# A change to a kernel

A Trainium2 kernel in Tile. Each change is traced through the code before it is run; then its result is given, and at the end why.

## The inputs

From the reference program:

~~~python
D_MODEL = 1024
BATCH = 1
SEQ = 2048
DEPTH = 1
DEC_BATCH = 8
DEC_SEQ = 8
PAST_LEN = 2048
PAGE_SIZE = 128
HEAD_DIM = 64
MIX_WIDTH = D_MODEL
A_W = MIX_WIDTH // 2
B_W = MIX_WIDTH - A_W
H_ATTN = A_W // HEAD_DIM
H_RWKV = B_W // HEAD_DIM
BRANCHES = ((128, 1), (512, 4), (2048, 16))
MAX_WINDOW = 2048
MAX_DIL = 16
Q_BLOCK = 128
NUM_BUCKETS = 32
MAX_DISTANCE = 2048
LORA_W = 64
LORA_A = 64
LORA_G = 160
N_SHIFT = 3 * B_W + LORA_W + LORA_A + LORA_G
N_IN = 3 * A_W + N_SHIFT
D_FF = 4 * D_MODEL
RMS_EPS = 1e-6
GN_EPS = 64e-5
NEG_INF = -1e30
kernel_name = 'hybrid_dilated_attn_rwkv7_step'
f32 = jnp.float32
_drawn_inputs = setup_inputs
def setup_inputs(seed: int = 0) -> dict:
    key = jax.random.key(seed)
    ks = jax.random.split(key, 32)
    L = DEPTH
    lw = min(MAX_WINDOW, PAST_LEN)
    nrm = lambda kk, shape, s: jax.random.normal(kk, shape, f32) * s
    return {
        'x_prompt': nrm(ks[0], (BATCH, SEQ, D_MODEL), 1.0),
        'x_sample': nrm(ks[1], (DEC_BATCH, DEC_SEQ, D_MODEL), 1.0),
        'cache_k_win': nrm(ks[2], (L, DEC_BATCH, lw, H_ATTN, HEAD_DIM), 1.0),
        'cache_v_win': nrm(ks[3], (L, DEC_BATCH, lw, H_ATTN, HEAD_DIM), 1.0),
        'state_wkv': nrm(ks[4], (L, DEC_BATCH, H_RWKV, HEAD_DIM, HEAD_DIM), 0.3),
        'state_shift': nrm(ks[5], (L, DEC_BATCH, N_SHIFT), 1.0),
        'bias_table': nrm(ks[6], (NUM_BUCKETS, H_ATTN), 0.5),
        'ln1_g': 1.0 + nrm(ks[7], (L, D_MODEL), 0.02),
        'w_in': nrm(ks[8], (L, D_MODEL, N_IN), D_MODEL ** -0.5),
        'q_norm_g': 1.0 + nrm(ks[9], (L, HEAD_DIM), 0.02),
        'k_norm_g': 1.0 + nrm(ks[10], (L, HEAD_DIM), 0.02),
        'mu_shift': jax.random.uniform(ks[11], (L, N_SHIFT), f32),
        'w0': jax.random.uniform(ks[12], (L, B_W), f32, -6.0, 1.0),
        'w_lora2': nrm(ks[13], (L, LORA_W, B_W), 0.1),
        'a0': nrm(ks[14], (L, B_W), 0.5),
        'a_lora2': nrm(ks[15], (L, LORA_A, B_W), 0.1),
        'g_lora2': nrm(ks[16], (L, LORA_G, B_W), LORA_G ** -0.5),
        'k_k': 0.85 + nrm(ks[17], (L, B_W), 0.05),
        'k_a': 1.0 + nrm(ks[18], (L, B_W), 0.05),
        'r_k': nrm(ks[19], (L, H_RWKV, HEAD_DIM), 0.1),
        'lnx_g': 1.0 + nrm(ks[20], (L, B_W), 0.02),
        'lnx_b': nrm(ks[21], (L, B_W), 0.02),
        'w_out': nrm(ks[22], (L, D_MODEL, D_MODEL), D_MODEL ** -0.5),
        'ln2_g': 1.0 + nrm(ks[23], (L, D_MODEL), 0.02),
        'w_mlp1': nrm(ks[24], (L, D_MODEL, D_FF), D_MODEL ** -0.5),
        'w_mlp2': nrm(ks[25], (L, D_FF, D_MODEL), D_FF ** -0.5),
    }
def setup_inputs(seed=0):
    import zlib
    import numpy as np
    out = dict(_drawn_inputs(seed))
    spreads = {}
    factors = {'q_norm_g': 154.715,
     'lnx_g': 21.77,
     'lnx_b': 23.059,
     'ln2_g': 9.632,
     'bias_table': 7.164,
     'r_k': 5.125}
    for name, (base, spread) in spreads.items():
        noise = np.random.default_rng([zlib.crc32(name.encode()), seed]).standard_normal(out[name].shape)
        drawn = base * np.exp(spread * noise) if base else spread * noise
        out[name] = __import__('jax').numpy.asarray(drawn.astype(out[name].dtype))
    for name, factor in factors.items():
        out[name] = (out[name] * factor).astype(out[name].dtype)
    return out
~~~

## The kernel

This version passes the check below. Parts that the changes do not touch are left out, as marked.

~~~python
from contextlib import ExitStack
import math
import numpy as np
import concourse.bass as bass
import concourse.tile as tile
from concourse import mybir
F32 = mybir.dt.float32
F32R = mybir.dt.float32r
AF = mybir.ActivationFunctionType
ALU = mybir.AluOpType
AX = mybir.AxisListType
PSUM = bass.MemoryType.PSUM
DRAM = bass.MemoryType.DRAM
P = 128
D = 1024
KT = D // P
T = 2048
NS = 64
NG = 4
GT = 512
# ... lines 21 to 29 left out
def host_inputs(inp):
# ... lines 31 to 34 left out
    for g in range(NG):
        cols = xT[:, :, g * GT:(g + 1) * GT]
        if g == 0:
            cols = np.concatenate([cols, xT[:, :, T:]], 2)
        out[f"xg{g}"] = f(cols)
    w = inp["w_in"][0]
    wr = np.zeros((15, P, KT, P), np.float32)
    for j in range(15):
        blk = w[:, 1536 + j * P:1536 + (j + 1) * P]
        wr[j, :, :, :blk.shape[1]] = blk.reshape(KT, P, -1).transpose(1, 0, 2)
    out["wr"] = wr
# ... lines 46 to 64 left out
    out["ident"] = np.eye(P, dtype=np.float32)
# ... lines 66 to 76 left out
    for ty in range(2):
# ... lines 78 to 81 left out
    d2 = np.zeros((P, 4, 2, 32), np.float32)
    for g in range(4):
        for ty in range(2):
            for c in range(4):
                d2[:, g, ty, 4 * ty + c] = pp[:, 0] // 8 == 4 * g + c
    out["mcon"] = f(np.concatenate([pp // 32 == np.arange(4), pp % 32 == np.arange(32), pp % 8 == np.arange(8), d2.reshape(P, 256)], 1))
    out["wsel"] = sl
# ... lines 89 to 137 left out
def build(tc, I, O, dbg=None, upto=9):
# ... lines 139 to 142 left out
def _build(ctx, tc, nc, I, O, dbg, upto):
    V, S, PE, G = nc.vector, nc.scalar, nc.tensor, nc.gpsimd
# ... lines 145 to 152 left out
    def pool(**kw):
        if kw.get("space") is not DRAM:
            kw["reuse_waits"] = "tile"
        return tc.tile_pool(**kw)
    const = ctx.enter_context(pool(name="const", bufs=1))
    dram = ctx.enter_context(pool(name="dram", bufs=1, space=DRAM))
    dat = ctx.enter_context(pool(name="dat", bufs=2, space=DRAM))
    ident = const.tile([P, P], F32, name="ident")
# ... lines 161 to 165 left out
    c1 = ph1.enter_context(pool(name="c1", bufs=1))
# ... lines 167 to 182 left out
    rw = ph1.enter_context(pool(name="rw", bufs=1))
    rw2 = ph1.enter_context(pool(name="rw2", bufs=2))
    rw3 = ph1.enter_context(pool(name="rw3", bufs=2))
    drw = ph1.enter_context(pool(name="drw", bufs=2, space=DRAM))
    pms = ph1.enter_context(pool(name="pms", bufs=2, space=PSUM))
    pch = ph1.enter_context(pool(name="pch", bufs=1, space=PSUM))
    prj = ExitStack()
    ppj = prj.enter_context(pool(name="ppj", bufs=3, space=PSUM, side="right"))
    nt = prj.enter_context(pool(name="nt", bufs=1, side="right"))
    wp = prj.enter_context(pool(name="wp", bufs=2, side="right"))
# ... lines 193 to 213 left out
    def sums(g):
# ... lines 215 to 231 left out
        if g == 0:
            nc.sync.dma_start(out=ln1, in_=I["ln1"])
            nc.sync.dma_start(out=ident, in_=I["ident"])
        G.tensor_tensor(rst, ssq, mhalf[:, 0:5], ALU.pow)
    def norm1(g):
# ... lines 237 to 240 left out
        tt(dg, bc(ident, 1, 4), bc(rst[:, 0:4], 2, P), ALU.mult)
        PE.matmul(rb[0], ones, dg.rearrange("p i n -> p (i n)"), start=True, stop=True)
        if g == 0:
            dgs = wp.tile([P, NS], F32, name="dgs", tag="vo")[:NS]
            tsc(dgs, ident[:NS, :NS], rst[:NS, 4:5], None, ALU.mult, ALU.bypass)
            PE.matmul(rb[1][:, :NS], ones[:NS], dgs, start=True, stop=True)
        nh, nl = [], []
        for k in range(KT):
# ... lines 249 to 252 left out
            for b in range(len(rb)):
                c0, c1 = b * 512, min(n, b * 512 + 512)
                stt(xg[:, c0:c1], xg[:, c0:c1], ln1[:, k:k + 1], rb[b][:, :c1 - c0], ALU.mult, ALU.mult)
            split(xg[:, :n], nh[k][:, :n], nl[k][:, :n])
        return nh, nl
    def wpanel(src, m):
        sh = list(src.shape)
        wr = wp.tile(sh, F32, name="wr", tag="wr")
        nc.sync.dma_start(out=wr, in_=src)
        wh = wp.tile(sh, F32R, name="wh", tag="wh", bufs=4)
        wl = wp.tile(sh, F32R, name="wl", tag="wl", bufs=4)
        split(wr[:, :, :m], wh[:, :, :m], wl[:, :, :m])
        return wh, wl
    def rproj(g, j, nh, nl):
        m = 32 if j == 14 else P
        chunks = [(0, 288), (288, 288)] if g == 0 else [(0, 512)]
        pss_ = [pj() for _ in chunks]
        for h in range(2):
            wh, wl = wpanel(I["wr"][j, :, 4 * h:4 * h + 4], m)
            for ps, (c0, n) in zip(pss_, chunks):
                i = 0
                for k in range(4):
                    for a, b in ((wh, nh), (wh, nl), (wl, nh)):
                        PE.matmul(ps[:m, :n], a[:, k, :m], b[h * 4 + k][:, c0:c0 + n], start=(h == 0 and i == 0), stop=(h == 1 and i == 11))
                        i += 1
        dst = wp.tile([P, GT + NS], F32, name="xst", tag="xg", bufs=3)
        for ps, (c0, n) in zip(pss_, chunks):
            np_ = min(c0 + n, GT) - c0
            act(dst[:m, c0:c0 + np_], ps[:m, :np_], AF.Copy, scale=mu1[:m, j:j + 1])
            stt(dst[:m, c0 + 1:c0 + np_], ps[:m, :np_ - 1], mu[:m, j:j + 1], dst[:m, c0 + 1:c0 + np_], ALU.mult, ALU.add)
            stt(dst[:m, c0:c0 + 1], carry[:m, j:j + 1], mu[:m, j:j + 1], dst[:m, c0:c0 + 1], ALU.mult, ALU.add)
            act(carry[:m, j:j + 1], ps[:m, np_ - 1:np_], AF.Copy)
            if c0 + n > GT:
# ... lines 286 to 324 left out
    def prep(st, p, n, r, k, v, sample):
# ... lines 326 to 353 left out
        for ty, rr in ((0, slice(0, 64)), (1, slice(64, 128))):
# ... lines 355 to 358 left out
        yield
# ... lines 360 to 368 left out
        ps = ms()
        for c in range(8):
            o = slice(c * 64, (c + 1) * 64)
            PE.matmul(ps[64:128, o], BK[0:64, p, c, :], L1[0:64, :, 0, c, p, :], start=True, stop=True, tile_position=(0, 64))
            PE.matmul(ps[0:64, o], BK[64:128, p, c, :], L1[64:128, :, 1, c, p, :], start=True, stop=True, tile_position=(64, 0))
        for ty, rr in ((0, slice(64, 128)), (1, slice(0, 64))):
# ... lines 375 to 380 left out
        vt = ms()
        for i in range(n // P):
            PE.transpose(vt[:, i * P:(i + 1) * P], v[:, i * P:(i + 1) * P], ident)
# ... lines 384 to 393 left out
    def bias_vectors():
# ... lines 395 to 405 left out
        for b in range(3):
            nc.sync.dma_start(out=bv1[:, b], in_=by_distance(I["oneh"][:, b], 384)[:8, :384])
            yield
        for h in range(8):
            nc.sync.dma_start(out=bvD[h].rearrange("p b n -> p (b n)"), in_=bc(bv1[h].rearrange("b n -> (b n)"), 0, P))
            yield
        for c in range(0, NSV, 512):
            n = min(512, NSV - c)
            nc.sync.dma_start(out=svD[:, :, c:c + n], in_=bc(by_distance(I["soneh"][:, c:c + n], n)[:8, :n], 1, 8))
            yield
# ... lines 416 to 426 left out
    def core(st, n, sample, g, fill):
# ... lines 428 to 437 left out
        for ty, r0 in ((0, 64), (1, 0)):
# ... lines 439 to 444 left out
        for ty, r0 in ((0, 64), (1, 0)):
            G.memset(L1[r0:r0 + C, 0, ty], 0.0)
        def transposed(c):
            wn = ("yps", "pu")[c // 2 % 2]
            ps = pch.tile([P, 512], F32, name=wn, tag=wn) if c >= 4 else ms()
            for i in range(4):
                PE.transpose(ps[:, i * P:(i + 1) * P], L1[:, 0, i % 2, c + i // 2].rearrange("p a t -> p (a t)"), ident)
# ... lines 452 to 457 left out
        def dprep(c, ci):
            tp = cs_()
            tpv = tp.rearrange("p (a f) -> p a f", a=4)
            for p in range(4):
                PE.transpose(tpv[:, p, :], BK[:, p, c:c + 2, :].rearrange("p c t -> p (c t)"), ident)
# ... lines 463 to 505 left out
        def norm(c, yps):
# ... lines 507 to 512 left out
            yield
            ysq = rw.tile([P, 8, 64], F32, name="ysq", tag="w", bufs=2)
            act(ysq, yc, AF.Square)
            yield
# ... lines 517 to 521 left out
            yield
            yield
            tt(yc, yc, bc(rs, 2, 64), ALU.mult)
            yield
            yt = cs_()
            ytv = yt.rearrange("p (h c t) -> p c h t", h=4, c=4)
            for i in range(4):
                PE.transpose(ytv[:, i], yc[:, 2 * i:2 * i + 2, :].rearrange("p a f -> p (a f)"), ident)
            mo = rw.tile([P, 4, P], F32, name="mo", tag="w", bufs=2)
            yield
# ... lines 532 to 546 left out
        def slot(n):
            for it in pend[:1]:
                if next(it, 0) == 0:
# ... lines 550 to 552 left out
        for c in range(nch):
# ... lines 554 to 558 left out
            for p in range(4):
                for ty, r0 in ((0, 64), (1, 0)):
                    PE.matmul(ua[r0:r0 + C, p], L1[:, 0, ty, c, p], z[:, ty, p], start=True, stop=True, tile_position=(0, r0))
# ... lines 562 to 567 left out
            for p in range(4):
                for ty, r0 in ((0, 0), (1, 64)):
                    PE.matmul(sp[r0:r0 + 64, p], d[:, ty, p], z[:, ty, p], start=True, stop=True, tile_position=(0, r0))
# ... lines 571 to 582 left out
            for ty in range(2):
                for p in range(4):
                    PE.matmul(yps[32 * p:32 * p + 32, c % 4, ty], L1[:, 1, ty, c, p], z[:, ty, p], start=True, stop=True, tile_position=(0, 32 * p))
# ... lines 586 to 595 left out
        at = 0
# ... lines 597 to 601 left out
    def proj(g, nh, nl):
        other = qkv(g, nh, nl) if g else iter(())
        for i, j in enumerate((12, 13, 14, 4, 0, 8, 5, 1, 9, 6, 2, 10, 7, 3, 11)):
            rproj(g, j, nh, nl)
            if g in (1, 2):
                next(bias, None)
            if i in AFTER[g]:
                next(other, None)
            if i == 12 and g + 1 < NG:
                sums(g + 1)
        for _ in other:
# ... lines 613 to 634 left out
    def preps(st, inputs, sample):
        before = iter(())
        for p in range(4):
            t = inputs(p)
            it = prep(st, p, UT, t[:, 0], t[:, 1], t[:, 2], sample)
            next(it)
            for _ in before:
                pass
            before = it
        for _ in before:
# ... lines 645 to 668 left out
    def qkv(g, nh, nl):
# ... lines 670 to 710 left out
        def transposed_out(cp, qn):
# ... lines 712 to 715 left out
            for pp in range(2):
                tp = pj()
                for i in range(4):
                    PE.transpose(tp[:, i * P:(i + 1) * P], qn[i // 2][:, i % 2, pp * P:(pp + 1) * P], ident)
# ... lines 720 to 731 left out
            if g == 0:
                t2 = pj()
                for pp in range(2):
                    PE.transpose(t2[:, pp * NS:(pp + 1) * NS], qn[2][:NS, 0, pp * P:(pp + 1) * P], ident[:NS, :NS])
# ... lines 736 to 741 left out
        for cp in range(6):
            if cp:
                yield
# ... lines 745 to 769 left out
    def pump(it):
        def fill(n):
            for _ in range(n):
                next(it, None)
        return fill
    sums(0)
    nhl = norm1(0)
    mu = cload("mu")
    shift0 = cload("shift0")
    mu1 = c1.tile([P, 15], F32, name="mu1")
    tsc(mu1, mu, -1.0, 1.0, ALU.mult, ALU.add)
    sho = c1.tile([P, 15, 9], F32, name="sho")
    V.memset(sho, 0.0)
    carry = sho[:, :, 8]
    pv = const.tile(list(I["pv"].shape), F32, name="c_pv")
    nc.sync.dma_start(out=pv, in_=I["pv"])
    qkg = cload("qkg")
    blk1 = cload("blk1")
    sel2 = cload("sel2")
    cmask = cload("cmask")
    rmask = c1.tile([P, 256], mybir.dt.bfloat16, name="rmask")
    G.memset(rmask, 1.0)
    G.memset(rmask[:, 0:256:C], 0.0)
    w0h = c1.tile([P, 4], F32, name="w0h")
    tsc(w0h, pv[:, 0, :], 0.5, None, ALU.mult, ALU.bypass)
    a0h = c1.tile([P, 4], F32, name="a0h")
    tsc(a0h, pv[:, 1, :], 0.5, None, ALU.mult, ALU.bypass)
    hkk = c1.tile([P, 4], F32, name="hkk")
    tsc(hkk, pv[:, 2, :], 0.5, None, ALU.mult, ALU.bypass)
    nkk = c1.tile([P, 4], F32, name="nkk")
    tsc(nkk, pv[:, 2, :], -1.0, None, ALU.mult, ALU.bypass)
    hka = c1.tile([P, 4], F32, name="hka")
    tsc(hka, pv[:, 3, :], 0.5, None, ALU.mult, ALU.bypass)
    oka = c1.tile([P, 4], F32, name="oka")
    tsc(oka, pv[:, 3, :], -0.5, 1.0, ALU.mult, ALU.add)
    kkv, rkv_, lxg, lxb = pv[:, 2, :], pv[:, 4, :], pv[:, 5, :], pv[:, 6, :]
    gq = c1.tile([P, 1], F32, name="gq")
    tsc(gq, qkg[:, 0:1], 0.125, None, ALU.mult, ALU.bypass)
    gk = qkg[:, 1:2]
    lwa = c1.tile([P, 512], F32, name="lwa")
    nc.sync.dma_start(out=lwa[0:64], in_=I["lw"])
    nc.sync.dma_start(out=lwa[64:128], in_=I["la"])
    lgh = c1.tile([P, 512], F32R, name="lgh")
    lgl = c1.tile([P, 512], F32R, name="lgl")
    lgt = c1.tile([96, 512], F32R, name="lgt")
    b_ = wp.tile([P, 512], F32, name="lgb", tag="qn", bufs=3)
    nc.sync.dma_start(out=b_, in_=I["lg"][0:128])
    act(lgh, b_, AF.Copy)
    tt(lgl, b_, lgh.bitcast(F32), ALU.subtract)
    b2 = wp.tile([P, 512], F32, name="lgb2", tag="qn", bufs=3)[:32]
    nc.sync.dma_start(out=b2, in_=I["lg"][128:160])
    act(lgt[0:32], b2, AF.Copy)
    act(lgt[32:64], b2, AF.Copy)
    tt(lgt[64:96], b2, lgt[0:32].bitcast(F32), ALU.subtract)
    for d in dt_:
        for ty in range(2):
            rr = slice(ty * 64, ty * 64 + 64)
            G.tensor_copy(d[rr, ty], bc(ident[rr, rr], 1, 4))
    proj(0, *nhl)
    bias = bias_vectors()
    urgent.at, tc.cur_priority = tc.cur_priority, tc.cur_priority + FILL
    with urgent():
        core(sample_unit(), UT, True, -1, lambda n: None)
    z = zt[core.count % NZ]
    G.memset(z[0:64, 0], 0.0)
    G.memset(z[64:128, 1], 0.0)
    for g in range(NG):
        for u in (2 * g, 2 * g + 1):
            with urgent():
                core(unit(u), UT, False, u, lambda n: None)
        if g + 1 < NG:
            proj(g + 1, *norm1(g + 1))
            if g + 2 == NG:
                nc.sync.dma_start(out=O["o_shift"], in_=sho)
    for _ in qkv(0, *norm1(0)):
        pass
    prj.close()
    ph1.close()
    ph2 = ExitStack()
    ph3 = ExitStack()
    kqa = ExitStack()
    at = ph2.enter_context(pool(name="at", bufs=1))
    ae = ph2.enter_context(pool(name="ae", bufs=1))
    ar = ph2.enter_context(pool(name="ar", bufs=1))
# ... lines 854 to 861 stand in the diff
        if b == 1:
            g, q = i // 4, i % 4
            return ap[:, (g - both) * 512 + q:(g + 1) * 512:4]
        return ap[:, i:T:16]
    def evac(dst, src):
        evac.n += 1
        if evac.n % 4 == 0:
            act(dst, src, AF.Copy)
        else:
            V.tensor_copy(dst, src)
    evac.n = 0
    def kq_load(p, steps=2):
        kq = kqs[p % 2]
        K = [[kq.tile([P, T], F32R, name=f"{nm}{ty}", tag="kq") for nm in ("kst", "klo", "qst")] for ty in range(2)]
        def pieces():
            for i in range(steps):
                cs = slice(i * T // steps, (i + 1) * T // steps)
                for ty in range(2):
                    for dst, src in zip(K[ty], (khD, klD, qD)):
                        nc.sync.dma_start(out=dst[:, cs].bitcast(F32), in_=src[p, ty].rearrange("x q t -> (x q) t")[:, cs])
                        yield
        return K, pieces()
    def bias_load(p, b):
        bts = []
        for ty in range(2):
            bt = ae.tile([P, 256], F32, name=f"bt{b}{ty}")
            nc.sync.dma_start(out=bt, in_=bass.AP(tensor=bvD.tensor, offset=bvD.offset + (2 * p + ty) * P * 1152 + b * 384 + 127, ap=[[1151, P], [1, 256]]))
            bts.append(bt)
        return bts
    def v_loads():
        for p in range(4):
            fs = slice(p * P, (p + 1) * P)
            for b in range(3):
                sv = vD.rearrange(("(i m) f -> m i f", "(g m q) f -> m g q f", "(m r) f -> m r f")[b], **({"m": P}, {"m": P, "q": 4}, {"r": 16})[b])
                for grp in range(4):
                    vt = ar.tile([P, 4, P], F32, name="vt", bufs=4)
                    nc.sync.dma_start(out=vt, in_=sv[:, grp, :, fs] if b == 1 else sv[:, grp * 4:grp * 4 + 4, fs])
                    yield vt
    vgen = v_loads()
    vq = []
    def next_v():
        while len(vq) < 3:
            v = next(vgen, None)
            if v is None:
# ... lines 906 to 911 stand in the diff
        if first:
            finish.old = finish.vt if grp else None
            finish.vt = next_v()
            finish.o = ppo.tile([P, 512], F32, name="o")
        o, vt, vp = finish.o, finish.vt, finish.old
        for y in range(len(work[0][1])):
            for ty in range(2):
                i, old, c0, fst, lst = work[ty][1][y]
                if b == 0:
# ... lines 921 to 927 stand in the diff
            act(ob[:, grp * 512:(grp + 1) * 512], o, AF.Copy)
        elif b == 1:
            act(ob[:, grp * 512:(grp + 1) * 512].rearrange("p (n q) -> p n q", q=4), o.rearrange("p (q n) -> p n q", q=4), AF.Copy)
        else:
            act(ob.rearrange("p (m r) -> p m r", r=16)[:, :, grp * 4:(grp + 1) * 4], o.rearrange("p (r m) -> p m r", r=4), AF.Copy)
    def turn(step):
        for e, blocks in step[5]:
# ... lines 935 to 941 stand in the diff
    def attention(p, pump, ahead):
        K, _ = ahead.pop(("kq", p))
        coming = iter(())
        st = at.tile([P, 2, 3, 4, 2, 4], F32, name="st", bufs=2)
        ob = [at.tile([P, T], F32, name=f"ob{b}", bufs=2 if b == 0 else 1) for b in range(3)]
        for b in range(3):
            bts = ahead.pop(("bias", p, b))
            if p < 3:
                if b == 1:
                    ahead["kq", p + 1] = kq_load(p + 1)
                    coming = ahead["kq", p + 1][1]
                if b:
                    ahead["bias", p + 1, b - 1] = bias_load(p + 1, b - 1)
            for grp in range(4):
                nt_ = 2 if b < 2 else 4
                for t2 in range(0, 4, nt_):
                    back = line.pop(0) if len(line) == LAG else None
                    if back:
                        turn(back)
                    tl = [grp * 4 + t2 + i for i in range(nt_)]
                    w = 512 // len(tl)
                    work = []
# ... lines 964 to 977 stand in the diff
                            for hb in range(n // P):
                                blocks.append((i, n // P - 1 - hb, c0 + hb * P, hb == 0, hb == n // P - 1))
                        work.append((e, blocks))
                    line.append((b, grp, ob[b], t2 == 0, t2 + nt_ == 4, work, []))
                    if back:
                        finish(back)
                    pump()
                    next(coming, None)
        for _ in coming:
            pass
        if p < 3:
            ahead["bias", p + 1, 2] = bias_load(p + 1, 2)
        while p == 3 and line:
            back = line.pop(0)
# ... lines 992 to 1001 stand in the diff
                G.tensor_tensor(mv2[:, ty, x], bc(st[:, x, 2, :, ty, :], 3, 8), bc(bc(rr2, 1, 4), 1, 4), ALU.mult)
            yield
        sw = at.tile([P, 6, P], F32, name="sw")
        ps = mp()
        flat = st.rearrange("p x b g t c -> p (x b g t c)")
# ... lines 1007 to 1024 stand in the diff
            v = sw[:, 2 * b + x]
            return v if b == 0 else v.rearrange("c (q n) -> c n q", q=(0, 4, 16)[b])
        def alike(ap, b):
            return ap if b == 0 else ap.rearrange("c (n q) -> c n q", q=(0, 4, 16)[b])
        nall = at.tile([P, P], F32, name="nall")
        V.tensor_copy(nall, nat(0, 0))
        for b in (1, 2):
            tt(alike(nall, b), alike(nall, b), nat(0, b), ALU.min)
        sc = at.tile([P, 3, P], F32, name="scw")
        for b in range(3):
            tt(alike(sc[:, b], b), alike(nall, b), nat(0, b), ALU.subtract)
        act(sc, sc, AF.Exp)
        yield
        dn = at.tile([P, P], F32, name="dn")
        dm = at.tile([P, P], F32, name="dm")
        tt(dn, sc[:, 0], nat(1, 0), ALU.mult)
        for b in (1, 2):
            tt(alike(dm, b), alike(sc[:, b], b), nat(1, b), ALU.mult)
            tt(dn, dn, dm, ALU.add)
        tsc(dn, dn, 1e-30, None, ALU.max, ALU.bypass)
        V.reciprocal(dn, dn)
        yield
        tt(sc, sc, bc(dn, 1, 3), ALU.mult)
        wh = at.tile([P, 2, 3, P], F32R, name="wh2", tag="sw")
        act(wh[:, 0], sc, AF.Copy)
        tt(wh[:, 1], sc, wh[:, 0].bitcast(F32), ALU.subtract)
        wD = dat.tile([6, 4, 8, P], F32, name="wD")
        for g in range(4):
            nc.sync.dma_start(out=wD[:, g].rearrange("a r n -> r a n"), in_=wh[32 * g:32 * g + 8].rearrange("p x b n -> p (x b) n").bitcast(F32))
# ... lines 1054 to 1066 stand in the diff
                yield
            nc.sync.dma_start(out=mixA[p, :, cs], in_=ob[0][:, cs])
    ahead = {("bias", 0, 0): bias_load(0, 0)}
    ahead["kq", 0] = kq_load(0, 4)
    for i, _ in enumerate(ahead["kq", 0][1]):
        if i == 5:
            vq.append(next(vgen))
    for b in range(1, 3):
        ahead["bias", 0, b] = bias_load(0, b)
    wsel = at.tile([P, 4, P], F32R, name="wsel")
    wsel0 = at.tile([P, 4, P], F32, name="wsel0", tag="pts", bufs=4)
    nc.sync.dma_start(out=wsel0, in_=I["wsel"])
    act(wsel, wsel0, AF.Copy)
    wrow = at.tile([P, 3, 512], F32R, name="wrow")
    G.memset(wrow.bitcast(F32), 0.0)
    mcon = at.tile([P, 300], F32, name="mcon")
    nc.sync.dma_start(out=mcon, in_=I["mcon"])
    mk1, rr1, rr2 = mcon[:, 0:4], mcon[:, 4:36], mcon[:, 36:44]
    d2 = mcon[:, 44:].rearrange("p (g t c) -> p g t c", g=4, t=2)
    zst = at.tile([P, 2, 4, 4, 32], F32, name="zst")
    G.memset(zst, 0.0)
    mv2 = at.tile([P, 2, 2, 4, 4, 8], F32, name="mv2")
    kvs = []
    def kv_tile():
        kv_tile.n += 1
        pl, bufs = kvs[kv_tile.n % len(kvs)]
        return pl.tile([P, 1024], F32, name="kv", bufs=bufs)
    kv_tile.n = -1
    def sample_attention(b, psa):
        pr = sat.tile([P, 136 + 520 + 1288], F32, name="pr")
        p1, p4, p16 = pr[:, 0:136], pr[:, 136:656], pr[:, 656:]
        nm = sat.tile([P, 3], F32, name="snm", bufs=2)
        dn = sat.tile([P, 3], F32, name="sdn", bufs=2)
        runs = (
            (0, 512, ((0, p1, sb1, 384, 0, 128), (1, p4, sb4, 0, 0, 512), (2, p16, sb16, 0, 0, 512))),
            (512, 512, ((2, p16, sb16, 0, 520, 512),)),
            (1024, 256, ((2, p16, sb16, 0, 1032, 256),)),
        )
        new = ((0, p1, sb1, 256, 128, 8), (1, p4, sb4, 256, 512, 8), (2, p16, sb16, 256, 512, 8))
        seen = set()
        for k0, n, parts in runs:
            ps = psa.tile([P, 512], F32, name="sc", tag="sp", bufs=2)
            for k1 in range(0, n, 256):
                kt = kv_tile().rearrange("p (q n) -> p q n", q=4)
                nc.sync.dma_start(out=kt, in_=I["kc"][b, (k0 + k1) // 256])
                for p in range(4):
                    PE.matmul(ps[32 * p:32 * p + 32, k1:k1 + 256], qbd[:, b, p], kt[:, p], start=True, stop=True, tile_position=(0, 32 * p))
            for p in range(4):
                if n == 256:
                    PE.matmul(ps[32 * p:32 * p + 32, 256:264], qbd[:, b, p], kSs[:, p, b * 8:b * 8 + 8], start=True, stop=True, tile_position=(0, 32 * p))
            for x, dst, bias, s0, d0, w in parts + (new if n == 256 else ()):
                V.tensor_tensor_reduce(out=dst[:, d0:d0 + w], in0=ps[:, s0:s0 + w], in1=bias[:, d0:d0 + w], scale=-1.0, scalar=nm[:, x:x + 1] if x in seen else 3e38, op0=ALU.add, op1=ALU.min, accum_out=nm[:, x:x + 1])
                seen.add(x)
            yield
        al = sat.tile([P, 1], F32, name="sal", bufs=2)
        V.tensor_reduce(al, nm, AX.X, ALU.min)
        for x, dst in ((2, p16), (1, p4), (0, p1)):
            act(dst, dst, AF.Exp, bias=al, scale=-1.0, accum_out=dn[:, x:x + 1])
        tt(p16[:, 0:520], p4, p16[:, 0:520], ALU.add)
        tt(p16[:, 384:520], p1, p16[:, 384:520], ALU.add)
        rd = sat.tile([P, 1], F32, name="srd", bufs=2)
        V.tensor_reduce(rd, dn, AX.X, ALU.add)
        V.reciprocal(rd, rd)
        yield
        o = psa.tile([P, 512], F32, name="ax", tag="ax")
        blocks = [(520 + i * P, P, 4 + i) for i in range(6)] + [(i * P, P, i) for i in range(4)] + [(512, 8, None)]
        for q0 in range(0, 11, 4):
            bl = blocks[q0:q0 + 4]
            vts = []
            for y in range(0, len(bl), 2):
                vt = kv_tile().rearrange("p (q n) -> p q n", q=2)
                kb = bl[y][2]
                if kb is None:
                    nc.sync.dma_start(out=vt[:8, 0], in_=vSD[b * 8:b * 8 + 8])
                else:
                    nc.sync.dma_start(out=vt, in_=I["vc"][b, kb // 2])
                vts.append(vt)
            pt = psa.tile([P, 512], F32, name="pt", tag="sp", bufs=2)
            pts = sat.tile([P, 512], F32, name="pts", bufs=2)
            for y, (c0, n, kb) in enumerate(bl):
                PE.transpose(pt[:n, y * P:(y + 1) * P], p16[:, c0:c0 + n], ident)
            if len(bl) == 4:
                V.tensor_copy(pts, pt)
            else:
                V.tensor_copy(pts[:, :2 * P], pt[:, :2 * P])
                V.tensor_copy(pts[:8, 2 * P:3 * P], pt[:8, 2 * P:3 * P])
            for y, (c0, n, kb) in enumerate(bl):
                for p in range(4):
                    PE.matmul(o[32 * p:32 * p + 32, 0:P], pts[:n, y * P + 32 * p:y * P + 32 * p + 32], vts[y // 2][:n, y % 2, p * P:(p + 1) * P], start=(q0 == 0 and y == 0), stop=(kb is None), tile_position=(0, 32 * p))
            yield
        os_ = sat.tile([P, P], F32, name="os", tag="pts", bufs=2)
        act(os_, o[:, :P], AF.Copy, scale=rd)
        tp = psa.tile([P, 512], F32, name="tp", tag="sp", bufs=2)
        PE.transpose(tp[:, :P], os_, ident)
        for ty in range(2):
            rr = slice(ty * 64, ty * 64 + 64)
            V.tensor_copy(attS[rr, :, b * 8:b * 8 + 8], tp[rr, :P].rearrange("p (h x) -> p h x", h=4)[:, :, ty * 8:ty * 8 + 8])
        yield
    def sample_all(psa):
        for b in range(8):
            yield from sample_attention(b, psa)
    NT = T + NS
    NC_ = 352
    HT = 352
    SQ = 88
    woh = [None] * KT
    wol = [None] * KT
    def wo_panel(w, k):
        woh[k], wol[k] = w[:, 0:D], w[:, D:]
        for o in range(0, D, 512):
            wr = we.tile([P, 512], F32, name="raw", bufs=3)
            nc.sync.dma_start(out=wr, in_=I["wo"][:, k, o:o + 512])
            split(wr, woh[k][:, o:o + 512], wol[k][:, o:o + 512])
    def mix_panel(pl, k, c0):
        mh = pl.tile([P, NC_], F32R, name="mh", bufs=5)
        ml = pl.tile([P, NC_], F32R, name="ml", bufs=5)
        src = (mixA if k < 4 else mixR)[k % 4]
        n = min(NC_, (T if k < 4 else NT) - c0)
        mr = we.tile([P, 512], F32, name="mr", tag="raw", bufs=3)
        nc.sync.dma_start(out=mr[:, :n], in_=src[:, c0:c0 + n])
        split(mr[:, :n], mh[:, :n], ml[:, :n])
        if n < NC_:
            split(attS[:, k], mh[:, n:], ml[:, n:])
        return mh, ml
    rest = iter(())
# ... lines 1192 to 1199 stand in the diff
        if p == 2:
            kqa.close()
            we = ph3.enter_context(pool(name="we", bufs=1, side="right"))
            sat = ph3.enter_context(pool(name="sat", bufs=1, side="right"))
    sbias = sat.tile([P, 136 + 520 + 1288], F32, name="sbias")
    sb1, sb4, sb16 = sbias[:, 0:136], sbias[:, 136:656], sbias[:, 656:]
    G.memset(sbias, 0.0)
    for h in range(8):
        r0 = 32 * (h // 2) + 8 * (h % 2)
        o0 = svD.offset + h * 8 * NSV + 7
        win = lambda b, c, n: bass.AP(tensor=svD.tensor, offset=o0 + b * 528 + c, ap=[[NSV - 1, 8], [1, n]])
        nc.sync.dma_start(out=sb1[r0:r0 + 8], in_=win(0, 384, 136))
        nc.sync.dma_start(out=sb4[r0:r0 + 8], in_=win(1, 0, 520))
        nc.sync.dma_start(out=sb16[r0:r0 + 8, :520], in_=win(2, 0, 520))
        nc.sync.dma_start(out=sb16[r0:r0 + 8, 520:].rearrange("i (m r) -> i m r", r=8), in_=bass.AP(tensor=svD.tensor, offset=o0 + 3 * 528, ap=[[NSV - 1, 8], [16, 96], [1, 8]]))
    qSs = sat.tile([P, 4, NS], F32, name="qSs", tag="pts", bufs=2)
    nc.sync.dma_start(out=qSs, in_=qSD.rearrange("h p t -> p h t"))
    kSs = sat.tile([P, 4, NS], F32, name="kSs")
    nc.sync.dma_start(out=kSs, in_=kSD.rearrange("h p t -> p h t"))
    qbd = sat.tile([P, 8, 4, 32], F32, name="qbd")
    G.memset(qbd, 0.0)
    for ty in range(2):
        rr = slice(ty * 64, ty * 64 + 64)
        for p in range(4):
            G.tensor_copy(qbd[rr, :, p, ty * 8:ty * 8 + 8], qSs[rr, p].rearrange("p (b i) -> p b i", i=8))
    attS = sat.tile([P, 4, NS], F32, name="attS")
    kvs.append((sat, 2))
    for k in (4, 5):
        wo_panel(we.tile([P, 2 * D], F32R, name=f"wo{k}"), k)
    mixed = {}
    for k in range(4, 8):
        mixed[k, 0] = mix_panel(we, k, 0)
    for _ in rest:
        pass
    ph2.close()
    for nm, t in (("mixR", mixR), ("mixA", mixA)):
        if nm in dbg:
            nc.sync.dma_start(out=dbg[nm], in_=t[:, :, :dbg[nm].shape[2]])
    if upto < 4:
        return
    ph4 = ExitStack()
    hp = ph4.enter_context(pool(name="hp", bufs=1))
    ln2 = hp.tile([P, KT], F32, name="ln2")
    nc.sync.dma_start(out=ln2, in_=I["ln2"])
    ssq = [hp.tile([P, 8], F32, name=f"ssq{i}") for i in range(3)]
    rst = [hp.tile([P, 8], F32, name=f"rst{i}") for i in range(3)]
    for t in ssq:
        V.memset(t, 1.0)
    def residual(g):
        return hp.tile([P, KT, 2 * HT], F32, name=f"res{g % 2}")
    def square_sums(h, i, c, ps, pl):
        sa = pl.tile([P, 4, SQ], F32, name="sq", tag="mt2", bufs=2)
        sb = pl.tile([P, 4, SQ], F32, name="sq", tag="mt2", bufs=2)
        act(sa, h[:, 0:4, c:c + SQ], AF.Square)
        act(sb, h[:, 4:8, c:c + SQ], AF.Square)
        tt(sa, sa, sb, ALU.add)
        tt(sa[:, :2], sa[:, :2], sa[:, 2:], ALU.add)
        tt(sa[:, 0], sa[:, 0], sa[:, 1], ALU.add)
        PE.matmul(ps[:SQ, 0:1], sa[:, 0], ones[:, 0:1], start=True, stop=True)
        V.tensor_copy(ssq[i // 8][:SQ, i % 8:i % 8 + 1], ps[:SQ, 0:1])
        if i % 8 == 7:
            q = ssq[i // 8]
            tsc(q, q, 1.0 / D, 1e-6, ALU.mult, ALU.add)
            G.tensor_tensor(rst[i // 8], q, mhalf[:, 0:8], ALU.pow)
    with pool(name="wo2", bufs=1) as wo2, pool(name="pwo", bufs=4, space=PSUM, side="right") as pwo, pool(name="psa", bufs=1, space=PSUM) as psa, pool(name="pst", bufs=1, space=PSUM) as pst:
        kvs.append((wo2, 2))
        sample = sample_all(psa)
        for k in (6, 7, 0, 1, 2, 3):
            wo_panel(kqb.tile([P, T], F32R, name="wo", tag="kq"), k)
        order = (4, 5, 6, 7, 0, 1, 2, 3)
        for c0 in range(0, NT, NC_):
            if c0 + NC_ == NT:
                for _ in sample:
                    pass
            g, q0 = c0 // (2 * HT), c0 % (2 * HT)
            if q0 == 0:
                res = residual(min(g, 1))
                res0 = res0 if g else res
            h = res[:, :, q0:q0 + NC_]
            nc.sync.dma_start(out=h, in_=I["xh"][:, :, c0:c0 + NC_])
            for k in order:
                if (k, c0) not in mixed:
                    mixed[k, c0] = mix_panel(we if k >= 4 else wo2, k, c0)
            for o in range(KT):
                ps = pwo.tile([P, 512], F32, name="pwo")
                i = 0
                for k in order:
                    mh, ml = mixed[k, c0]
# ... lines 1288 to 1291 left out
                for _ in range(2):
                    next(sample, None)
            if g:
                nc.sync.dma_start(out=hD[:, :, c0:c0 + NC_], in_=h)
            if c0 + NC_ < NT:
                for i in range(NC_ // SQ):
                    square_sums(h, c0 // SQ + i, i * SQ, pst.tile([P, 512], F32, name="pst"), wo2)
    ph3.close()
    mw = ph4.enter_context(pool(name="mw", bufs=2))
    with pool(name="mm", bufs=1, side="right") as mm, pool(name="pm", bufs=8, space=PSUM) as pm:
# ... lines 1302 to 1325 left out
        def normed(g, h, mb):
# ... lines 1327 to 1329 left out
            tt(dg[:SQ], bc(ident[:SQ, :SQ], 1, 8), bc(rst[g][:SQ], 2, SQ), ALU.mult)
# ... lines 1331 to 1336 left out
            yield
# ... lines 1338 to 1348 left out
            for k in range(4):
                B11, B12, B21, B22 = (scaled(V, k, x, c) for x in range(2) for c in range(2))
                S = [tmp() for _ in range(4)]
                sums_b(V if g == 0 and k % 2 else G, S, B11, B12, B21, B22)
                for i, t in enumerate((B11, B21, B22, *S)):
                    if i not in done:
                        split(t, mb[i][0][:, k], mb[i][1][:, k])
                    if i == 2:
                        yield
                yield
        def first(f, mb, late, out):
            A = []
            for x in range(2):
                for y in range(2):
                    wr = mw.tile([P, 4, P], F32, name="wr", tag="wr", bufs=8)
                    nc.sync.dma_start(out=wr, in_=I["w1"][f + 16 * x, :, 4 * y:4 * y + 4])
                    A.append(wr)
            A11, A12, A21, A22 = A
            S = [mw.tile([P, 4, P], F32, name="wr", tag="wr", bufs=8) for _ in range(4)]
# ... lines 1368 to 1402 left out
        def second(r, hs, h, last, base, beside):
            for o in range(KT):
                wr = mw.tile([P, 4, P], F32, name="wr", tag="wr", bufs=8)
                nc.sync.dma_start(out=wr, in_=I["w2"][r, o])
                wh, wl = parts(wr)
# ... lines 1408 to 1418 left out
                next(beside, None)
        h, mb = res0, []
        for _ in normed(0, h, mb):
            pass
        for g in range(3):
            late = []
            nh = None
            for r in range(8):
                hs = []
                for f in (2 * r, 2 * r + 1):
                    out = [[mm.tile([P, 2 * HT], F32R, name=f"f{x}", bufs=4) for x in "hl"] for _ in range(2)]
# ... lines 1430 to 1444 left out
                for _ in beside:
# ... lines 1446 to 1453 left out
    I = {n: nc.dram_tensor("in_" + n, a.shape, mybir.dt.from_np(a.dtype), kind="ExternalInput").ap() for n, a in host.items()}
# ... lines 1455 to 1478 left out
~~~

## The check

Each version is built for the chip and then run in the instruction-level simulator with its race detector on. The run must end, and the outputs must be finite and agree with the reference within bounds. A version can fail by a data race, a semaphore race, a deadlock, NaN or inf, wrong values, a read of memory that it has not written, or a refusal by the build. The simulator fills memory that was never written with NaN and refuses most reads of bytes that still belong to an earlier tile. Tile gives a tile its slot at its first write; tiles of one tag take their slots in the order in which the code first writes them, while other ready work may be reordered; a deadlock over slots is found when the kernel is built. The race detector takes semaphore waits and drains, with what follows from them, as order. Queue order serves between TensorE's matmuls and transposes, except in the row-tile case below; on another engine it does not order a compute instruction's write after an earlier compute instruction's read, whatever the distance. It also counts as data races, when nothing orders them, two engines on one PSUM bank and 32-partition quadrant, reads included; two matmuls from different row tiles of one tiling mode into one bank and quadrant; and two Pool instructions in which different Q7 cores both read or both write the same 16 partitions, the cores being counted from each operand's start partition. A wait on an engine's compute instruction covers its earlier compute instructions. Most reads of SBUF or PSUM bytes last written under another tensor's name are refused, padding included.

## Change 1, to the kernel above

~~~diff
--- before.py
+++ after.py
@@ -854,8 +854,9 @@
     kqb = ph3.enter_context(pool(name="kqb", bufs=6, side="right"))
     kqs = [kqa.enter_context(pool(name="kqa", bufs=6)), kqb]
     ppo = ph2.enter_context(pool(name="ppo", bufs=2, space=PSUM, side="right"))
-    psc = ph2.enter_context(pool(name="psc", bufs=4, space=PSUM, side="right"))
+    psc = ph2.enter_context(pool(name="psc", bufs=3, space=PSUM, side="right"))
     ppt = ph2.enter_context(pool(name="ppt", bufs=2, space=PSUM))
+    pax = ph2.enter_context(pool(name="pax", bufs=1, space=PSUM))
     def cols(ap, b, i, both):
         if b == 0:
             return ap[:, (i - both) * P:(i + 1) * P]
@@ -906,6 +907,10 @@
                 break
             vq.append(v)
         return vq.pop(0)
+    def mul(*a, **k):
+        tc.keep_in_program_order(PE.matmul(*a, **k))
+    def turned(*a, **k):
+        tc.keep_in_program_order(PE.transpose(*a, **k))
     line = []
     def finish(step):
         b, grp, ob, first, last, work, ptss = step
@@ -921,7 +926,7 @@
                     kv = vt[:, i % 4 - old] if i % 4 >= old else vp[:, 3]
                 else:
                     kv = (vp if old else vt)[:, i % 4]
-                PE.matmul(o[ty * 64:ty * 64 + 64, (i % 4) * P:(i % 4 + 1) * P], kv[:, ty * 64:ty * 64 + 64], ptss[ty][:, y * P:(y + 1) * P], start=fst, stop=lst, tile_position=(0, ty * 64))
+                mul(o[ty * 64:ty * 64 + 64, (i % 4) * P:(i % 4 + 1) * P], kv[:, ty * 64:ty * 64 + 64], ptss[ty][:, y * P:(y + 1) * P], start=fst, stop=lst, tile_position=(0, ty * 64))
         if not last:
             return
         if b == 0:
@@ -935,7 +940,7 @@
             pt = ppt.tile([P, 512], F32, name="pt")
             pts = at.tile([P, 512], F32, name="pts", bufs=4)
             for y, (i, old, c0, fst, lst) in enumerate(blocks):
-                PE.transpose(pt[:, y * P:(y + 1) * P], e[:, c0:c0 + P], ident)
+                turned(pt[:, y * P:(y + 1) * P], e[:, c0:c0 + P], ident)
             nb = len(blocks)
             evac(pts[:, :nb * P], pt[:, :nb * P])
             step[6].append(pts)
@@ -964,14 +969,14 @@
                     for ty in range(2):
                         kst, klo, qst = K[ty]
                         ps = psc.tile([P, 512], F32, name="sc")
-                        e = ae.tile([P, 512], F32, name="e", bufs=2 * LAG + 2)
+                        e = ae.tile([P, 512], F32, name="e", bufs=2 * LAG)
                         blocks = []
                         for x, i in enumerate(tl):
                             both = b < 2 and not (i == 0 if b == 0 else i < 4)
                             n = 256 if both else 128
                             c0 = x * w + w - n
-                            PE.matmul(ps[:, c0:c0 + n], cols(qst, b, i, False), cols(kst, b, i, both), start=True, stop=False)
-                            PE.matmul(ps[:, c0:c0 + n], cols(qst, b, i, False), cols(klo, b, i, both), start=False, stop=True)
+                            mul(ps[:, c0:c0 + n], cols(qst, b, i, False), cols(kst, b, i, both), start=True, stop=False)
+                            mul(ps[:, c0:c0 + n], cols(qst, b, i, False), cols(klo, b, i, both), start=False, stop=True)
                             nm, dn = st[:, 0, b, i // 4, ty, i % 4:i % 4 + 1], st[:, 1, b, i // 4, ty, i % 4:i % 4 + 1]
                             V.tensor_tensor_reduce(out=e[:, c0:c0 + n], in0=ps[:, c0:c0 + n], in1=bts[ty][:, 256 - n:256], scale=-1.0, scalar=3e38, op0=ALU.add, op1=ALU.min, accum_out=nm)
                             act(e[:, c0:c0 + n], e[:, c0:c0 + n], AF.Exp, bias=nm, scale=-1.0, accum_out=dn)
@@ -992,10 +997,10 @@
             turn(back)
             finish(back)
         return merge(p, ob, st)
-    LAG = 2
+    LAG = 3
     def merge(p, ob, st):
         def mp():
-            return psc.tile([P, 512], F32, name="sc")
+            return psc.tile([P, 512], F32, name="sc") if p == 3 else pax.tile([P, 512], F32, name="ax")
         for ty in range(2):
             for x in range(2):
                 G.tensor_tensor(zst[:, x, :, :, 4 * ty:4 * ty + 4], bc(st[:, x, 1, :, ty, :].rearrange("p g q -> p q g"), 3, 4), bc(bc(mk1, 1, 4), 1, 4), ALU.mult)
@@ -1007,18 +1012,18 @@
         for x in range(2):
             for g in range(4):
                 c0 = x * 96 + g * 8
-                PE.matmul(ps[32 * g:32 * g + 32, x * P:x * P + P], flat[:, c0:c0 + 32], ident, start=True, stop=True, tile_position=(0, 32 * g))
+                mul(ps[32 * g:32 * g + 32, x * P:x * P + P], flat[:, c0:c0 + 32], ident, start=True, stop=True, tile_position=(0, 32 * g))
         for x in range(2):
             for q in range(4):
                 for g in range(4):
                     c0 = 256 + x * P + q * 32
-                    PE.matmul(ps[32 * g:32 * g + 32, c0:c0 + 32], zst[:, x, q, g], rr1, start=True, stop=True, tile_position=(0, 32 * g))
+                    mul(ps[32 * g:32 * g + 32, c0:c0 + 32], zst[:, x, q, g], rr1, start=True, stop=True, tile_position=(0, 32 * g))
         act(sw[:, 0:4].rearrange("p a n -> p (a n)"), ps, AF.Copy)
         yield
         ps = mp()
         for g in range(4):
             for ty in range(2):
-                PE.matmul(ps[32 * g:32 * g + 32, 0:256], d2[:, g, ty], mv2[:, ty].rearrange("p x g c m -> p (x g c m)"), start=(ty == 0), stop=(ty == 1), tile_position=(0, 32 * g))
+                mul(ps[32 * g:32 * g + 32, 0:256], d2[:, g, ty], mv2[:, ty].rearrange("p x g c m -> p (x g c m)"), start=(ty == 0), stop=(ty == 1), tile_position=(0, 32 * g))
         act(sw[:, 4:6].rearrange("p a n -> p (a n)"), ps[:, 0:256], AF.Copy)
         yield
         def nat(x, b):
@@ -1054,13 +1059,13 @@
         wr = wrow
         for x in range(2):
             nc.sync.dma_start(out=wr[x * 8:x * 8 + 8].bitcast(F32), in_=wD[3 * x:3 * x + 3].rearrange("b g (t c) n -> (g t) b (c n)", t=2))
-        yield
-        yield
+        for _ in range(6 if p < 3 else 1):
+            yield
         for g in range(4):
             cs = slice(g * 512, (g + 1) * 512)
             for b in range(3):
                 ps = mp()
-                PE.matmul(ps, wsel[:, g], wr[:, b], start=True, stop=True)
+                mul(ps, wsel[:, g], wr[:, b], start=True, stop=True)
                 tt(ob[b][:, cs], ps, ob[b][:, cs], ALU.mult)
                 if b:
                     (V if p == 3 else G).tensor_tensor(ob[0][:, cs], ob[0][:, cs], ob[b][:, cs], ALU.add)
@@ -1192,8 +1197,7 @@
     for p in range(4):
         before = rest
         def pump():
-            for _ in range(2):
-                next(before, None)
+            next(before, None)
         rest = attention(p, pump, ahead)
         for _ in before:
             pass
~~~

### Trace

1. Hunks in order.
 - Pools: `psc` bufs 4 to 3 (right side PSUM), new `pax` bufs 1 (left side PSUM).
 - `mul` and `turned` wrap `PE.matmul` and `PE.transpose` in `tc.keep_in_program_order`.
 - `finish`, `turn` and the score matmuls use these wrappers.
 - `e` bufs changes from `2 * LAG + 2` to `2 * LAG`; `LAG` goes from 2 to 3, so 6 slots before and 6 after.
 - `merge`: `mp()` takes `pax` for p < 3 and `psc` for p == 3; its matmuls use `mul`.
 - The two yields before the weight loop become 6 for p < 3, or 1 for p == 3.
 - `pump` advances the previous merge once per step instead of twice.

2. PSUM count. Before: `ppo` 2 + `psc` 4 + `ppt` 2 = 8 banks. After: 2 + 3 + 2 + 1 = 8. Each tile is [128, 512] F32, 2048 bytes, one bank. The right side holds 5 and the left 3. `ph1` and `prj` are closed earlier, so their PSUM pools are gone. At `ph2.close()` all four go, `pax` included, since it is entered in `ph2`. The space fits exactly.

3. Does `e` with 6 slots deadlock at `LAG = 3`? Each step writes two `e` tiles (ty = 0, 1). In the loop, `back = line.pop(0) if len(line) == LAG else None`, and then `turn(back)` runs before the new `e` tiles are written. Steps 0, 1 and 2 fill `line` with 3 steps and 6 `e` tiles. At step 3, `len(line) == 3`, step 0 is popped, and `turn` transposes its two `e` tiles into `pt`. Those are the last readers of step 0's `e`: `finish` reads only `ptss`. The new step 3 then writes `e` tiles 6 and 7 into the slots of step 0, whose readers precede in code. Six slots serve exactly, with no cycle in program order.

4. `pts`: 4 slots, two per step. `turn(step 0)` writes 2, and `finish(step 0)` reads them in the same iteration, after the scores. The next `turn` writes 2 more, and a third takes the slots of the first, finished two iterations before. The `turn` hunk does not change that count.

5. `vt` has 4 slots. `next_v` keeps `vq` at up to 3 and pops one, and `finish.old` holds the previous tile. When `finish` starts group g it fetches V until 3 are in `vq`, then pops one. Live tiles are 2 queued, the current one and the old one: 4. The refill to 3 happens in `next_v` before the pop, when the live set is 2 queued plus the former current (now `old`) plus the one just loaded, which takes the slot of the tile before `old`. That tile's readers, the previous group's matmuls, are earlier in code. LAG only delays `finish` evenly, so this count holds.

6. `bt{b}{ty}` tags sit in `ae`, bufs 1. `bias_load(p + 1, b - 1)` is called at the start of branch b of p. Its WAR is against `V.tensor_tensor_reduce` of branch b - 1, whose scores are issued at line-entry time rather than in `finish`. All those reads precede in code, so LAG has no bearing. K tiles likewise: the `kq_load(p + 1)` tiles go in the other pool, `kqs[(p+1) % 2]`, last used by pair p - 1, whose scores are all done.

7. `ob` is the next question. `ob0` has 2 slots, `ob1` and `ob2` have 1. Pair p + 1 allocates new `ob` tiles, but first writes them in `finish`. The lagging steps from pair p still finish into pair p's `ob[2]` through `line`, during p + 1's first 3 steps. Steps per pair: b = 0 and 1 give 4 groups × 2 = 8 each, b = 2 gives 4, so 20. Pair p's merge reads `ob[b]` and must have been issued in code before pair p + 1 first writes the single-slot `ob1`. Pair p + 1's branch 1 starts at step 8 and its first group's last step is step 9, finished at step 9 + 3 = 12. `finish` comes before `pump()` in the iteration, so by that write 12 pumps (iterations 0..11) have run.

8. Count the merge of pair p, p < 3, with one `next` per step. Its printed yields: after the `mv2` loop; after `act(sw[:, 0:4]`; after `act(sw[:, 4:6]`; after Exp; after the reciprocal; then 6 yields; then the weight loop. Lines between are printed: the `for g in range(4)` loop over `wD` carries no printed yield. That is 5 + 6 = 11 yields, so the weight loop begins on the 12th `next`, in iteration 11. Its body does g, b with `yield` at an inner place (the line after `G.tensor_tensor`, whose indentation matches the b loop or its `if`), 8 or 12 yields in total. So at iteration 12, when `finish` writes `ob1` of pair p + 1, most of pair p's reads of `ob[1]` have not been written in code.

9. Does that deadlock? New `ob1` needs the single slot, and pair p's `ob1` is released only after all its accessors, among them `tt(ob[b][:, cs], ps, ob[b][:, cs])` for g = 1..3. Those come later in code. If Tile may run other ready work ahead, the merge instructions need not wait on the `act` into new `ob1`: their own operands are `ps` (pax), `wr` and old `ob`. But the merge matmuls are now kept in program order on PE. The `act(ob..., o)` write is on ScalarE. PE work following it needs `o` slots: `ppo` has 2, so the third `o` after the blocked one cannot be written until the evacuation frees one.

10. The chain follows. In iteration 12 group 0 of branch 1 is blocked at the `act` into `ob1`. Group 1's `o` (iterations 13, 14) takes the other bank. Group 2's `o` is first written in `finish` at iteration 15, and it needs group 0's bank. PE matmuls up to that one, in program order, include merge weight matmuls written up to iteration 14: `next` calls 12 to 15. The last weight matmul (12 in all) must precede the iteration 15 `finish` in code for the chain to break.

11. With a yield per b (`if b:` plus `yield` at depth of the b loop, as the printed indentation of 16 spaces fits), 12 matmuls span `next` calls 12..23, that is iterations 11..22. By iteration 14, only 4 matmuls are issued, g = 0 and the first of g = 1. The `ob[1]` reads of g = 1..3 need matmuls placed after group 2's first matmul.

12. Correction on indentation: the printed yield has 16 spaces, the same as `ps = mp()`, inside the b loop; so one per (g, b). The `mixA` DMA sits at g level. The last `ob[1]` read is the 11th matmul, iteration 21. PE order then holds it behind iteration 15's `mul(o...)`, which waits on the bank of the blocked `act`, which waits on release of old `ob1`. That is a cycle.

13. Cross-check with the earlier version: 2 per step, 5 + 2 = 7 yields + 12 = 19 calls, done at iteration 9; `ob1` was first written at 9 + 2 = 11. The merge was complete before the write. The new arithmetic needs 11 + 12 = 23 calls against 12. `ob0` with 2 slots raises no such question, and `ob2` is written later (branch 2 starts at step 16, finished at 19).

14. Order of the new PE/PSUM accesses: `pax` with one slot is allocated in sequence, each `ps` read by `tt` or `act` before the next. No race is visible there; Tile supplies the waits.

15. Forecast. The single-slot `ob1` is requested at iteration 12, while the reads that free it are written through iteration 21, and `keep_in_program_order` shuts off reordering on PE. The slot cycle is certain on any schedule if the order is enforced, and is found at build. The remaining doubt is what the wrapper permits. A deadlock is the expected first failure.

Verdict before the run: it deadlocks (chance of passing: 13 in 100).

### Result

The version deadlocked.

~~~text
DeadlockException: Deadlock detected!
Tile kst0_17264 (needed by I-17317, InstDMACopy from kernel.py::882) is waiting for a slot of tag 'kq' of pool 'kqb' (bufs=6); all of that tag's slots are held by klo0_15105, klo1_15108, kst0_15104, kst1_15107, qst0_15106, qst1_15109.
Tile bt20_16794 (needed by I-16795, InstDMACopy from kernel.py::889) is waiting for a slot of tag 'bt20' (without tag= or offset=, a tile's tag is its name) of pool 'ae' (bufs=1); all of that tag's slots are held by bt20_15707.
Tile bt21_16796 (needed by I-16797, InstDMACopy from kernel.py::889) is waiting for a slot of tag 'bt21' (without tag= or offset=, a tile's tag is its name) of pool 'ae' (bufs=1); all of that tag's slots are held by bt21_15709.
Tile bt00_17270 (needed by I-17271, InstDMACopy from kernel.py::889) is waiting for a slot of tag 'bt00' (without tag= or offset=, a tile's tag is its name) of pool 'ae' (bufs=1); all of that tag's slots are held by bt00_16166.
Tile bt01_17272 (needed by I-17273, InstDMACopy from kernel.py::889) is waiting for a slot of tag 'bt01' (without tag= or offset=, a tile's tag is its name) of pool 'ae' (bufs=1); all of that tag's slots are held by bt01_16168.
Tile ob1_15713 (needed by I-16376, InstActivation from kernel.py::152) is waiting for a slot of tag 'ob1' (without tag= or offset=, a tile's tag is its name) of pool 'at' (bufs=1); all of that tag's slots are held by ob1_14823.
Tile vt_16647 (needed by I-16648, InstDMACopy from kernel.py::899) is waiting for a slot of tag 'vt' (without tag= or offset=, a tile's tag is its name) of pool 'ar' (bufs=4); all of that tag's slots are held by vt_16248, vt_16334, vt_16415, vt_16513.
Tile bt10_17633 (needed by I-17634, InstDMACopy from kernel.py::889) is waiting for a slot of tag 'bt10' (without tag= or offset=, a tile's tag is its name) of pool 'ae' (bufs=1); all of that tag's slots are held by bt10_16529.
[cut]
~~~

## Trying a fix

Steps 7 to 13 found it. ob1_15713 waits for ob1_14823, the only ob1 slot; the waiting kq, bt and vt tiles likely follow, though the message is cut. A repair must finish the old ob1 reads before iteration 12; two merge advances per step do so without more SBUF.

~~~diff
--- before.py
+++ after.py
@@ -1198,5 +1198,6 @@
         before = rest
         def pump():
-            next(before, None)
+            for _ in range(2):
+                next(before, None)
         rest = attention(p, pump, ahead)
         for _ in before:
~~~

The mv2 yield stands inside the ty loop, so twelve yields precede the weights. The last old ob1 read comes on call 23 and the last ob2 read on call 24; iterations 0 to 11 supply 24 calls. Weights start in iteration 6, after the lagging ob2 writes of iterations 0 to 2. Pool totals stay unchanged. The margin is one call, and a fault hidden by the deadlock remains the risk. Chance of passing: 84 in 100.

The patched version passed the check.

The run confirms that the slot cycle is gone; the patched version was not run on a chip. The patch cures the fault and gives up one hunk, the single advance per step. "must finish the old `ob1` reads before iteration 12" is too strict: on the chain of step 10 they have to stand before iteration 15's `mul(o...)`, or `ob1` needs a second slot, which by the same count would still leave `ob2` short in pair 3. Shortening the wait of six yields alone would not be enough: with none of the six, the last `ob1` read is still on call 17, iteration 16. No run tested either.

## Why change 1 failed

The rule is the code's: with one `ob1` slot and matmuls kept in program order, the old tile's last read has to be written before any matmul that waits, through a bank of `o`, for the copy into the new tile. Before the change, two `next` calls per pump put that read at call 19, iteration 9, against a first write in iteration 11.

On a chip. The build stops while the instructions are being ordered, so no program exists and nothing reaches a chip.

The trace in hindsight. Steps 7 to 10 decided it, with the right cause: the single `ob1` slot, the slow merge, two `o` banks and the matmul order.

Step 7, "must have been issued in code before pair p + 1 first writes": too strict, since the copy may wait as long as no matmul written before the old reads waits for it. Step 8, "5 + 6 = 11 yields": 12, since the mv2 `yield` is inside `for ty`; the loop starts on call 13, iteration 12. Step 9, "the third `o` after the blocked one": it is the second after it, as step 10 has it. Step 10, "calls 12 to 15": weight calls are 13 to 15; its "last weight matmul (12 in all)": the 11th is enough for `ob1`, as step 12 has it. Step 11, "12..23" and "only 4 matmuls": 13..24 and 3. Its "iterations 11..22" and the "iteration 21" of steps 12 and 15: attention has iterations 0 to 19, so call 23 falls in the drain `for _ in before`. Step 13, "7 + 12 = 19 calls": 8 + 12 = 20 yields, the last `ob1` read on call 19. Its "11 + 12 = 23 calls": 12 + 12 = 24, the last `ob[1]` read on call 23. Its "`ob2` is written later" holds but does not clear `ob2`: in pair 3 the drain `while p == 3 and line` writes the second `o` after the blocked copy when only 20 calls have been made, and the last `ob2` read is on call 24.

The patched version passes with the wrapper and the six yields kept, so neither is a fault by itself. The doubt about the wrapper is not settled by a run of its own: the deadlock agrees with an enforced order, but no version of the change without the wrapper is shown.

To carry over. When a change slows a generator that reads single-slot tiles while order is fixed on an engine, count the calls to its last read of each tile against the first instruction on that engine that has to wait, here through a PSUM bank, for the write of the tile's successor, with yields inside loops counted per trip.
